# A change to a kernel

A Trainium2 kernel in Tile. Each change is traced through the code before it is run; then its result is given, and at the end why.

## The inputs

From the reference program:

~~~python
D_MODEL = 1024
BATCH = 1
SEQ = 1024
DEPTH = 1
N_HEADS = 8
HEAD_DIM = 64
ATTN_WIDTH = N_HEADS * HEAD_DIM
IDX_HEADS = 8
IDX_DIM = 64
TOPK_MAX = 256
Q_BLOCK = 64
POOL_WIDTH = D_MODEL - ATTN_WIDTH
POOL_WINDOWS = (2, 4, 8, 16)
N_POOL_GROUPS = len(POOL_WINDOWS)
POOL_GROUP_DIM = POOL_WIDTH // N_POOL_GROUPS
D_FF = -(-8 * D_MODEL // (3 * 256)) * 256
ROPE_THETA = 10000.0
LN_EPS = 1e-5
ALPHA = (2.0 * DEPTH) ** 0.25
BETA = (8.0 * DEPTH) ** -0.25
N_MOD = 6
IN_SPLITS = (ATTN_WIDTH, ATTN_WIDTH, ATTN_WIDTH, POOL_WIDTH,
             IDX_HEADS * IDX_DIM, IDX_DIM, IDX_HEADS)
W_IN_COLS = sum(IN_SPLITS)
kernel_name = "hymba_dsa_pool_deepnorm_adaln"
_drawn_inputs = setup_inputs
def setup_inputs(seed: int = 0) -> dict:
    key = jax.random.key(seed)
    ks = jax.random.split(key, 16)
    f32 = jnp.float32
    x = jax.random.normal(ks[0], (BATCH, SEQ, D_MODEL), f32)
    c = jax.random.normal(ks[1], (BATCH, D_MODEL), f32)
    w_mod = jax.random.normal(ks[2], (DEPTH, D_MODEL, N_MOD * D_MODEL), f32) * (0.5 * D_MODEL ** -0.5)
    b_mod = 0.02 * jax.random.normal(ks[3], (DEPTH, N_MOD * D_MODEL), f32)
    col_scale = np.concatenate([
        np.full(ATTN_WIDTH, 1.0), np.full(ATTN_WIDTH, 1.0),
        np.full(ATTN_WIDTH, BETA), np.full(POOL_WIDTH, BETA),
        np.full(IDX_HEADS * IDX_DIM, 1.0), np.full(IDX_DIM, 1.0), np.full(IDX_HEADS, 1.0)
    ]).astype(np.float32) * (D_MODEL ** -0.5)
    w_in = jax.random.normal(ks[4], (DEPTH, D_MODEL, W_IN_COLS), f32) * jnp.asarray(col_scale)
    w_pool = jax.random.normal(ks[5], (DEPTH, N_POOL_GROUPS, POOL_GROUP_DIM, POOL_GROUP_DIM), f32) * (POOL_GROUP_DIM ** -0.5)
    pool_scale = 1.0 + 0.1 * jax.random.normal(ks[6], (DEPTH, POOL_WIDTH), f32)
    w_o = jax.random.normal(ks[7], (DEPTH, D_MODEL, D_MODEL), f32) * (BETA * D_MODEL ** -0.5)
    ln1_g = 1.0 + 0.02 * jax.random.normal(ks[8], (DEPTH, D_MODEL), f32)
    ln1_b = 0.02 * jax.random.normal(ks[9], (DEPTH, D_MODEL), f32)
    w_gate = jax.random.normal(ks[10], (DEPTH, D_MODEL, D_FF), f32) * (D_MODEL ** -0.5)
    w_up = jax.random.normal(ks[11], (DEPTH, D_MODEL, D_FF), f32) * (BETA * D_MODEL ** -0.5)
    w_down = jax.random.normal(ks[12], (DEPTH, D_FF, D_MODEL), f32) * (BETA * D_FF ** -0.5)
    ln2_g = 1.0 + 0.02 * jax.random.normal(ks[13], (DEPTH, D_MODEL), f32)
    ln2_b = 0.02 * jax.random.normal(ks[14], (DEPTH, D_MODEL), f32)
    return {"x": x, "c": c, "w_mod": w_mod, "b_mod": b_mod, "w_in": w_in,
            "w_pool": w_pool, "pool_scale": pool_scale, "w_o": w_o,
            "ln1_g": ln1_g, "ln1_b": ln1_b, "w_gate": w_gate, "w_up": w_up,
            "w_down": w_down, "ln2_g": ln2_g, "ln2_b": ln2_b}
def setup_inputs(seed=0):
    import zlib
    import numpy as np
    out = dict(_drawn_inputs(seed))
    spreads = {}
    factors = {'b_mod': 8.0,
     'pool_scale': 8.0,
     'ln1_g': 8.841,
     'ln1_b': 8.357,
     'ln2_g': 7.54,
     'ln2_b': 7.87}
    for name, (base, spread) in spreads.items():
        noise = np.random.default_rng([zlib.crc32(name.encode()), seed]).standard_normal(out[name].shape)
        drawn = base * np.exp(spread * noise) if base else spread * noise
        out[name] = __import__('jax').numpy.asarray(drawn.astype(out[name].dtype))
    for name, factor in factors.items():
        out[name] = (out[name] * factor).astype(out[name].dtype)
    return out
~~~

## The kernel

This version passes the check below.

~~~python
import math
from contextlib import ExitStack
import numpy as np
import concourse.bass as bass
import concourse.tile as tile
from concourse import mybir
from concourse.masks import make_identity
from concourse._compat import with_exitstack
F32 = mybir.dt.float32
F32R = mybir.dt.float32r
I32 = mybir.dt.int32
I16 = mybir.dt.int16
U16 = mybir.dt.uint16
BF16 = mybir.dt.bfloat16
AF = mybir.ActivationFunctionType
ALU = mybir.AluOpType
P = 128
S = 1024
D = 1024
NT = S // P
KT = D // P
NH = 8
HD = 64
TOPK = 256
FF = 2816
NFT = FF // P
ALPHA = 2.0 ** 0.25
LN_EPS = 1e-5
WINDOWS = (2, 4, 8, 16)
BIG = 1.0e30
NEG = -3.0e38
NOT_TAKEN = -(2.0 ** 100)
STEP_A = 4.4
STEP_D = 2.6
GROUP_US = 6.0
UNIT_US = 4.0
def f_(ap):
    return ap.bitcast(F32)
@with_exitstack
def decoder_layer_kernel(
    ctx: ExitStack,
    tc: tile.TileContext,
    x_in, xT_in, c_in, cs_in, cnt_in, crow_in, wma_in, wmc_in, wmg_in, bcol_in, bg_in,
    wiq_in, wikw_in, wu_in, wq_in, wk_in, wv_in, wpool_in, pscale_in, wo_in,
    lncol_in, ln_in, wg_in, wup_in, wd_in, out, dbg=None,
):
    nc = tc.nc
    V, A, G, T, SP = nc.vector, nc.scalar, nc.gpsimd, nc.tensor, nc.sync
    area, at = {}, (nc.sbuf_base + 31) // 32 * 32
    for nm_, words in (("H", 16384), ("W", 8192), ("K", 8192), ("V", 8192), ("X", 8640), ("R", 3072),
                       ("G", 1024), ("T", 2048), ("C", 1280)):
        area[nm_] = at
        at += 4 * words
    nc.alloc_sbuf_tensor("arena", [P, (at - nc.sbuf_base) // 4], F32)
    ps2 = ctx.enter_context(tc.tile_pool(name="ps2", bufs=2, space=bass.MemoryType.PSUM))
    ps1 = ctx.enter_context(tc.tile_pool(name="ps1", bufs=4, space=bass.MemoryType.PSUM))
    def buf(where, off, n, name, dt=F32):
        return nc.alloc_sbuf_tensor_at(f"{name}_{where}{off}", [P, n], dt, offset=area[where] + 4 * off).ap()
    n_ps = [0]
    def psA(nm="pa"):
        n_ps[0] += 1
        return ps1.tile([P, 512], F32, tag="ps1", name=f"{nm}_{n_ps[0]}")
    def psB(nm="pb"):
        n_ps[0] += 1
        return ps2.tile([P, 1024], F32, tag="ps2", name=f"{nm}_{n_ps[0]}")
    def dump(name, ap, r=False):
        if dbg is not None and name in dbg:
            SP.dma_start(dbg[name], ap)
    hT = [buf("H", k * 2048, 2048, "hT", F32R) for k in range(KT)]
    WS = [buf("W", k * 2048, 2048, "ws", F32R) for k in range(4)]
    RAW = [buf("R", i * 1024, 1024, "raw") for i in range(3)]
    GR = buf("G", 0, 1024, "gr")
    XS = buf("X", 0, 4224, "score")
    C = buf("C", 0, 768, "const")
    att, atm = buf("C", 768, 256, "att"), buf("C", 1024, 256, "atm")
    co = [0]
    def const(n):
        a = C[:, co[0] : co[0] + n]
        co[0] += n
        assert co[0] <= 768
        return a
    ccol = const(8)
    silc = const(8)
    bcol = const(32)
    SP.dma_start(ccol, c_in)
    ident = const(128)
    make_identity(nc, ident)
    ones = const(128)
    G.memset(ones, 1.0)
    cmask = const(256)
    G.memset(cmask, 0.0)
    G.affine_select(cmask[:, 128:256], cmask[:, 128:256], pattern=[[-1, P]], compare_op=ALU.is_ge,
                    fill=-BIG, base=0, channel_multiplier=1)
    lnc = const(16)
    m1 = const(16)
    m2 = const(16)
    h2c = const(16)
    wq8 = const(64)
    pscale = const(4)
    cnt = const(64)
    n_raw = [0]
    def raw_slot():
        n_raw[0] += 1
        return RAW[(n_raw[0] - 1) % 3]
    def split(dst, raw, n, lo_eng=None):
        A.activation(dst[:, 0:n], raw, AF.Copy)
        (lo_eng or V).tensor_tensor(dst[:, n : 2 * n], raw, f_(dst[:, 0:n]), ALU.subtract)
    def load_w(dst, src, lo_eng=None):
        raw = raw_slot()
        SP.dma_start(raw, src)
        split(dst, raw, 1024, lo_eng)
    def hh(k, lo, t0, n):
        b = 1024 if lo else 0
        return hT[k][:, b + t0 : b + t0 + n]
    def ww(k, lo, c0, n):
        b = (1024 if lo else 0) + (k % 2) * 512
        return WS[k // 2][:, b + c0 : b + c0 + n]
    SPLITS = ((0, 0), (0, 1), (1, 0))
    def mm_k(ps, lhs, rhs, ks):
        for k in ks:
            for m, (a, b) in enumerate(SPLITS):
                T.matmul(ps, lhs(k, a), rhs(k, b), start=(k == 0 and m == 0), stop=(k == KT - 1 and m == 2))
    ikst = buf("V", 4608, 1024, "ikst")
    wik = buf("K", 0, 1152, "wik", F32R)
    wmr = [buf("K", 2048 + i * 2048, 2048, "wm") for i in range(3)]
    xtr = [buf("V", i * 1024, 1024, "xt") for i in range(7)]
    wik_raw = buf("X", 5248, 576, "wikraw")
    srow = buf("X", 4224, 1024, "srow")
    SP.dma_start(srow, crow_in.to_broadcast([P, 1024]))
    A.activation(srow, srow, AF.Silu)
    psq = {}
    pb0, pb1 = psB("iq"), psB("iq")
    psq[2], psq[3] = pb0[:, 0:512], pb0[:, 512:1024]
    psq[4], psq[5] = pb1[:, 0:512], pb1[:, 512:1024]
    psq[6] = psA("iq")
    psk = [psA("ik"), psA("ik")]
    def wikk(k, lo):
        b = (576 if lo else 0) + k * 72
        return wik[:, b : b + 72]
    def dot(wm, col):
        V.tensor_tensor_reduce(wm, wm, srow, 1.0, 0.0, ALU.mult, ALU.add, col)
    for j in range(KT):
        wm = wmr[j % 3]
        for hf in range(2):
            SP.dma_start(wm[:, hf * 1024 : (hf + 1) * 1024], wma_in[j][:, hf * 1024 : (hf + 1) * 1024])
        xt = xtr[j % 7]
        SP.dma_start(xt, xT_in[j])
        if j == 0:
            SP.dma_start(bcol, bcol_in)
        if j % 2 == 0:
            raw_iq = raw_slot()
            SP.dma_start(raw_iq, wiq_in[j // 2])
        if j == 0:
            SP.dma_start(wik_raw, wikw_in)
        mj = m1[:, 2 * j : 2 * j + 2]
        for hf in range(2):
            dot(wm[:, hf * 1024 : (hf + 1) * 1024], mj[:, hf : hf + 1])
        V.tensor_tensor(mj, mj, bcol[:, 2 * j : 2 * j + 2], ALU.add)
        V.tensor_scalar(mj[:, 0:1], mj[:, 0:1], 1.0, None, ALU.add)
        A.activation(hT[j][:, 0:1024], xt, AF.Identity, bias=mj[:, 1:2], scale=mj[:, 0:1])
        V.tensor_scalar(xt, xt, mj[:, 0:1], mj[:, 1:2], ALU.mult, ALU.add)
        V.tensor_tensor(hT[j][:, 1024:2048], xt, f_(hT[j][:, 0:1024]), ALU.subtract)
        if j % 2 == 0:
            split(WS[j // 2], raw_iq, 1024, G)
        if j == 0:
            split(wik, wik_raw, 576)
        for t in range(2, 7):
            mm_k(psq[t], lambda k, a: hh(k, a, t * P, P), lambda k, b: ww(k, b, 0, 512), [j])
        for c in range(2):
            mm_k(psk[c][0:72, :], lambda k, b: wikk(k, b), lambda k, a: hh(k, a, c * 512, 512), [j])
    dump("m1", m1)
    cs = GR
    SP.dma_start(cs, cs_in)
    csv = cs.rearrange("p (t two d) -> p t two d", two=2, d=64)
    V.tensor_scalar(silc, ccol, -1.0, None, ALU.mult)
    A.activation(silc, silc, AF.Exp)
    V.tensor_scalar(silc, silc, 1.0, None, ALU.add)
    V.reciprocal(silc, silc)
    V.tensor_tensor(silc, silc, ccol, ALU.mult)
    def rope(eng, dst, tmp, src, cosv, sinv):
        sv = src.rearrange("p n (two d) -> p n two d", two=2)
        tv = tmp.rearrange("p n (two d) -> p n two d", two=2)
        s4 = sinv.rearrange("p n (two d) -> p n two d", two=2)
        eng.tensor_tensor(tv, sv[:, :, ::-1, :], s4, ALU.mult)
        eng.tensor_tensor(dst, src, cosv, ALU.mult)
        eng.tensor_tensor(dst, dst, tmp, ALU.add)
    def bc(ap, n):
        return ap.unsqueeze(1).to_broadcast([P, n, 64])
    v3 = lambda ap: ap.rearrange("p (n d) -> p n d", d=64)
    def rope_tok(eng, raw, tmp, t):
        rope(eng, v3(raw), v3(tmp), v3(raw), bc(csv[:, t, 0, :], 8), bc(csv[:, t, 1, :], 8))
    iqraw = buf("V", 0, 3072, "iqraw")
    iqtmp = buf("V", 3072, 512, "iqtmp")
    ql2 = buf("V", 3584, 1024, "ql", F32R)
    rbr = buf("V", 5632, 1536, "rope")
    q_d = tc.dram_tile([NT, P, 512], F32, name="q_d")
    pool_d = tc.dram_tile([4, P, S], F32, name="pool_d")
    ptmp = buf("C", 768, 512, "ptmp")
    n_rb = [0]
    def rope_pool(t, pp):
        raw = rbr[:, (n_rb[0] % 3) * 512 : (n_rb[0] % 3) * 512 + 512]
        n_rb[0] += 1
        A.activation(raw, pp, AF.Copy)
        rope_tok(G, raw, ptmp, t)
        return raw
    def proj_pieces(t, w0=0):
        pp = psA("pj")
        def piece(k0):
            return lambda: mm_k(pp, lambda k, a: hh(k, a, t * P, P), lambda k, b: ww(k, b, 0, 512), [k0, k0 + 1])
        return pp, [piece(k0) for k0 in range(0, KT, 2)]
    q_spill = []
    raws = {}
    def q_evac(t, pp):
        q_spill.append((t, rope_pool(t, pp)))
    def q_flush(keep):
        while len(q_spill) > keep:
            t, raw = q_spill.pop(0)
            SP.dma_start(q_d[t], raw)
    def iq_take(i):
        A.activation(iqraw[:, (i - 2) * 512 : (i - 1) * 512], psq[i], AF.Copy)
    def iq_raw(i):
        return iqraw[:, (i - 2) * 512 : (i - 1) * 512]
    pp7, pcs7 = proj_pieces(7)
    psq[7] = pp7
    macc = buf("X", 5504, 1024, "modacc")
    MRING = [buf("T", 0, 1024, "modraw"), buf("T", 1024, 1024, "modraw"), buf("X", 6528, 1024, "modraw"),
             buf("V", 7168, 1024, "modraw")]
    n_m = [0]
    def mring():
        n_m[0] += 1
        return MRING[n_m[0] % 4]
    def gate_acc(row, acc, ring, ahead):
        slots = []
        def load(k):
            if k < KT:
                wm = ring()
                SP.dma_start(wm, wmg_in[row, k])
                slots.append(wm)
        for k in range(ahead):
            load(k)
        for k in range(KT):
            load(k + ahead)
            if k == 0:
                V.tensor_scalar(acc, slots[k], silc[:, 0:1], None, ALU.mult)
            else:
                V.scalar_tensor_tensor(acc, slots[k], silc[:, k : k + 1], acc, ALU.mult, ALU.add)
            yield
    def mods():
        SP.dma_start(lnc, lncol_in)
        slots = []
        def load(u):
            if u < 16:
                wm = mring()
                SP.dma_start(wm, wmc_in[u // 8, u % 8])
                slots.append(wm)
        for u in range(3):
            load(u)
        for u in range(16):
            load(u + 3)
            dot(slots[u], m2[:, u : u + 1])
            yield
        V.tensor_tensor(m2, m2, bcol[:, 16:32], ALU.add)
        V.scalar_tensor_tensor(h2c[:, 0:8], m2[:, 8:16], 1.0, lnc[:, 0:8], ALU.add, ALU.mult)
        V.scalar_tensor_tensor(h2c[:, 8:16], m2[:, 8:16], 1.0, lnc[:, 8:16], ALU.add, ALU.mult)
        V.tensor_tensor(h2c[:, 8:16], h2c[:, 8:16], m2[:, 0:8], ALU.add)
        yield from gate_acc(0, macc, mring, 3)
    mod_steps = mods()
    for kp in range(3):
        raws[kp] = raw_slot()
        SP.dma_start(raws[kp], wq_in[kp])
    for _ in range(4):
        next(mod_steps)
    pcs7[0]()
    pcs7[1]()
    for c in range(2):
        A.activation(ikst[0:72, c * 512 : (c + 1) * 512], psk[c][0:72, :], AF.Copy)
    pk = [psA("ikt"), psA("ikt")]
    for t in range(NT):
        T.transpose(pk[t // 4][:, (t % 4) * 128 : (t % 4) * 128 + 72], ikst[0:72, t * P : (t + 1) * P], ident[0:72, 0:72])
    pcs7[2]()
    pcs7[3]()
    iq_take(2)
    ikr = buf("X", 5248, 512, "ikr")
    ikt = buf("X", 5760, 512, "ikt")
    for c in range(2):
        pv = pk[c].rearrange("p (t d) -> p t d", d=128)
        rope(V, v3(ikr)[:, c * 4 : c * 4 + 4], v3(ikt)[:, c * 4 : c * 4 + 4], pv[:, :, 0:64],
             csv[:, c * 4 : c * 4 + 4, 0, :], csv[:, c * 4 : c * 4 + 4, 1, :])
        V.tensor_scalar(wq8.rearrange("p (t h) -> p t h", h=8)[:, c * 4 : c * 4 + 4, :], pv[:, :, 64:72],
                        float(np.float32(8.0 ** -0.5)), None, ALU.mult)
    rope_tok(V, iq_raw(2), iqtmp, 2)
    for _ in range(8):
        next(mod_steps)
    for kp in range(3):
        split(WS[kp], raws[kp], 1024, V if kp == 1 else G)
    raws[3] = raw_slot()
    SP.dma_start(raws[3], wq_in[3])
    for i in range(3, 7):
        iq_take(i)
    split(WS[3], raws[3], 1024)
    iq_take(7)
    for i in range(3, NT):
        rope_tok(G, iq_raw(i), ptmp, i)
    qpend = []
    pp, pcs = proj_pieces(0)
    pcs[0]()
    pcs[1]()
    ikE = buf("K", 2048, 1024, "ikE", F32R)
    ikO = buf("K", 3072, 1024, "ikO", F32R)
    qa2 = buf("K", 0, 2048, "qa", F32R)
    rrr = buf("K", 4096, 4096, "relu")
    def q_transpose(src):
        pt = psA("qT")
        for pr in range(4):
            T.transpose(pt[:, pr * P : (pr + 1) * P], src[:, pr * P : (pr + 1) * P], ident)
        return pt
    def q_operands(pt, qa, ql):
        pv = pt.rearrange("p (r t) -> p r t", t=P)
        qv = qa.rearrange("p (r e t) -> p r e t", e=2, t=P)
        A.activation(qv[0:64, :, 0, :], pv[0:64], AF.Copy)
        A.activation(qv[64:128, :, 1, :], pv[64:128], AF.Copy)
        A.activation(qv[64:128, :, 0, :], pv[0:64], AF.Copy)
        A.activation(qv[0:64, :, 1, :], pv[64:128], AF.Copy)
        lv = ql.rearrange("p (r t) -> p r t", t=P)
        V.tensor_tensor(lv[0:64], pv[0:64], f_(qv[0:64, :, 0, :]), ALU.subtract)
        V.tensor_tensor(lv[64:128], pv[64:128], f_(qv[64:128, :, 1, :]), ALU.subtract)
    def chunks(n):
        return [(c, min(512, n - c)) for c in range(0, n, 512)]
    def scores_pair(ps_e, ps_o, qa, ql, pr, kE, kO, n):
        for ps_, e, ks in ((ps_e, 0, kE), (ps_o, 1, kO)):
            for c0, w in chunks(n):
                T.matmul(ps_[:, c0 : c0 + w], qa[:, (2 * pr + e) * P : (2 * pr + e + 1) * P], ks[:, c0 : c0 + w],
                         start=True, stop=False)
        for c0, w in chunks(n):
            for ps_, e, ks in ((ps_e, 0, kE), (ps_o, 1, kO)):
                rows = slice(64 * e, 64 * e + 64)
                T.matmul(ps_[:, c0 : c0 + w], ql[rows, pr * P : (pr + 1) * P], ks[rows, c0 : c0 + w],
                         start=False, stop=True)
    pt2 = q_transpose(iq_raw(2))
    for c in range(2):
        pt = psA("ikT")
        for t in range(4):
            T.transpose(pt[0:64, t * P : (t + 1) * P], ikr[:, (c * 4 + t) * 64 : (c * 4 + t + 1) * 64], ident)
        cc = slice(c * 512, (c + 1) * 512)
        A.activation(ikE[0:64, cc], pt[0:64, :], AF.Copy)
        A.activation(ikO[64:128, cc], pt[0:64, :], AF.Copy)
        V.tensor_tensor(ikE[64:128, cc], pt[0:64, :], f_(ikE[0:64, cc]), ALU.subtract)
        V.tensor_tensor(ikO[0:64, cc], pt[0:64, :], f_(ikE[0:64, cc]), ALU.subtract)
    dump("ikr", ikr)
    dump("wq8", wq8)
    def iq_ops(i):
        return qa2[:, (i % 2) * 1024 : (i % 2) * 1024 + 1024], ql2[:, (i % 2) * 512 : (i % 2) * 512 + 512]
    q_operands(pt2, *iq_ops(2))
    pcs[2]()
    pcs[3]()
    qpend.append((0, pp))
    s_off, o = {}, 0
    for i in range(2, NT):
        s_off[i] = o
        o += P * (i + 1)
    assert o == 4224
    def score(i):
        return XS[:, s_off[i] : s_off[i] + P * (i + 1)]
    n_rr = [0]
    qt = [1, None, []]
    def q_piece():
        if not qt[2]:
            if qt[0] >= NT:
                return
            qt[1], qt[2] = proj_pieces(qt[0])
        qt[2].pop(0)()
        if not qt[2]:
            qpend.append((qt[0], qt[1]))
            qt[0] += 1
    for i in range(2, NT):
        n = P * (i + 1)
        qa, ql = iq_ops(i)
        sc = score(i)
        for pr in range(4):
            pe, po = psB("lg"), psB("lg")
            scores_pair(pe, po, qa, ql, pr, ikE, ikO, n)
            q_piece()
            if pr == 1 and i + 1 < NT:
                nxt = q_transpose(iq_raw(i + 1))
            for e, pp in ((0, pe), (1, po)):
                h = 2 * pr + e
                rr = rrr[:, (n_rr[0] % 4) * 1024 : (n_rr[0] % 4) * 1024 + n]
                n_rr[0] += 1
                A.activation(rr, pp[:, 0:n], AF.Relu, scale=0.125)
                w1 = wq8[:, i * 8 + h : i * 8 + h + 1]
                if h == 0:
                    V.tensor_scalar(sc, rr, w1, 0.0, ALU.mult, ALU.add)
                else:
                    V.scalar_tensor_tensor(sc, rr, w1, sc, ALU.mult, ALU.add)
            next(mod_steps, None)
            if pr == 1 and i + 1 < NT:
                q_operands(nxt, *iq_ops(i + 1))
            if pr == 2 and qpend:
                q_flush(1)
                q_evac(*qpend.pop(0))
        dg = sc[:, n - P : n]
        G.affine_select(dg, dg, pattern=[[-1, P]], compare_op=ALU.is_ge, fill=NEG, base=0, channel_multiplier=1)
        dump(f"score{i}", sc)
    keysA = {2: (0, 192), 3: (192, 256), 4: (448, 320), 5: (768, 384)}
    kA = buf("X", 4224, 1152, "keysA")
    kD = buf("T", 0, 960, "keysD")
    junkD = buf("T", 960, 512, "junkD").bitcast(BF16)
    junkA = buf("T", 1472, 384, "junkA").bitcast(BF16)
    colsA = buf("X", 5376, 128, "colsA")
    colsD = buf("X", 8576, 64, "colsD")
    keys = {i: kA[:, o : o + w].bitcast(I16) for i, (o, w) in keysA.items()}
    keys[6], keys[7] = kD[:, 0:448].bitcast(I16), kD[:, 448:960].bitcast(I16)
    biased = set()
    def bisect(tiles, cols, on_act, step):
        nt = len(tiles)
        col = lambda q: cols[:, q * 4 : q * 4 + nt]
        cntc, kp, sg, cand, pr, M, ng, th, ib, thr = (col(q) for q in range(10))
        kv = {i: keys[i] for i in tiles}
        one = lambda c, m: c[:, m : m + 1]
        for m, i in enumerate(tiles):
            V.tensor_scalar(junkD[:, 0 : P * (i + 1)], score(i), 0.0, 0.0, ALU.is_ge, ALU.add, accum_out=one(cntc, m))
            yield 1.2 * i / 7
        V.tensor_scalar(pr, cntc, float(TOPK), None, ALU.is_ge)
        V.tensor_scalar(sg, pr, 2.0, -1.0, ALU.mult, ALU.add)
        for m, i in enumerate(tiles):
            n = P * (i + 1)
            V.tensor_scalar(one(kp, m), one(pr, m), -float(2 * TOPK - 1 - n), -float(n - TOPK + 1), ALU.mult, ALU.add)
        for m, i in enumerate(tiles):
            sc = score(i)
            V.tensor_scalar(sc, sc, one(sg, m), None, ALU.mult)
            hv = sc.bitcast(I16).rearrange("p (n two) -> p n two", two=2)
            V.tensor_copy(kv[i], hv[:, :, 1])
            if on_act:
                V.tensor_scalar(one(thr, m), one(kp, m), -2.0, -float(P * (i + 1)), ALU.mult, ALU.add)
            yield 1.2 * i / 7
        def search_v(bits, base, low):
            V.memset(cand, float(1 << (bits - 1)))
            for b in range(bits - 1, -1, -1):
                for m, i in enumerate(tiles):
                    dt = U16 if low else I16
                    V.tensor_scalar(junkD[:, 0 : P * (i + 1)].bitcast(dt), kv[i].bitcast(dt), one(cand, m), one(base, m),
                                    ALU.is_ge, ALU.add, accum_out=one(cntc, m))
                yield 0.0
                V.tensor_scalar(pr, cntc, 0.0, float(1 << b), ALU.is_ge, ALU.mult)
                off = -float(1 << (b - 1)) if b > 0 else -1.0
                V.scalar_tensor_tensor(cand, pr, off, cand, ALU.add, ALU.add)
                yield step
        def search_a(bits, low):
            V.memset(cand, 0.5 - float(1 << (bits - 1)))
            for b in range(bits - 1, -1, -1):
                for m, i in enumerate(tiles):
                    A.activation(junkA[:, 0 : P * (i + 1)], kv[i].bitcast(U16 if low else I16), AF.Sign, bias=one(cand, m),
                                 accum_out=one(cntc, m))
                yield 0.6 * step
                V.tensor_tensor(pr, cntc, thr, ALU.is_ge)
                V.tensor_scalar(pr, pr, -float(1 << b), float(1 << (b - 1)) if b > 0 else 1.0, ALU.mult, ALU.add)
                V.tensor_tensor(cand, cand, pr, ALU.add)
                yield 0.4 * step
            V.tensor_scalar(cand, cand, -1.0, 0.5, ALU.mult, ALU.add)
        yield from (search_a(15, False) if on_act else search_v(15, kp, False))
        V.tensor_copy(M, cand)
        for m, i in enumerate(tiles):
            V.tensor_scalar(junkD[:, 0 : P * (i + 1)].bitcast(I16), kv[i], one(M, m), one(kp, m), ALU.is_gt, ALU.add,
                            accum_out=one(ng, m))
            lv = score(i).bitcast(U16).rearrange("p (n two) -> p n two", two=2)
            V.scalar_tensor_tensor(kv[i].bitcast(U16), kv[i], one(M, m), lv[:, :, 0], ALU.is_equal, ALU.mult)
            if on_act:
                V.tensor_scalar(one(thr, m), one(ng, m), -2.0, -float(P * (i + 1)), ALU.mult, ALU.add)
            yield 1.8 * i / 7
        yield from (search_a(16, True) if on_act else search_v(16, ng, True))
        V.tensor_copy(ib.bitcast(I32), M)
        V.tensor_scalar(ib.bitcast(I32), ib.bitcast(I32), 16, None, ALU.logical_shift_left)
        V.tensor_copy(th.bitcast(I32), cand)
        V.tensor_tensor(th.bitcast(I32), th.bitcast(I32), ib.bitcast(I32), ALU.bitwise_or)
        V.tensor_tensor(M, th, sg, ALU.mult)
        for m, i in enumerate(tiles):
            n = P * (i + 1)
            sc = score(i)
            T1 = one(M, m)
            eq, lt = kv[i].bitcast(BF16), junkD[:, 0:n]
            V.tensor_scalar(sc, sc, one(sg, m), None, ALU.mult)
            V.tensor_scalar(eq, sc, T1, None, ALU.is_equal)
            V.tensor_scalar(lt, sc, T1, float(TOPK - n), ALU.is_lt, ALU.add, accum_out=one(ng, m))
            V.tensor_scalar(sc, lt, NOT_TAKEN, None, ALU.mult)
            V.tensor_scalar(one(ng, m), one(ng, m), -0.5, None, ALU.add)
            yield 3.0 * i / 7
            V.tensor_tensor_scan(lt[:, ::-1], eq[:, ::-1], eq[:, ::-1], one(ng, m), ALU.add, ALU.bypass)
            V.scalar_tensor_tensor(eq, lt, 0.0, eq, ALU.is_lt, ALU.mult)
            yield 2.5 * i / 7
            V.scalar_tensor_tensor(sc, eq, NOT_TAKEN, sc, ALU.mult, ALU.add)
            dump(f"bias{i}", sc)
            biased.add(i)
            yield 1.2 * i / 7
    streams = [[1.0, bisect([4, 5], colsA[:, 0:64], True, STEP_A)], [2.0, bisect([2, 3], colsA[:, 64:128], True, STEP_A)],
               [0.0, bisect([7, 6], colsD, False, STEP_D)]]
    clock = [0.0]
    def advance():
        st = min(streams, key=lambda a: a[0])
        try:
            st[0] += next(st[1])
        except StopIteration:
            streams.remove(st)
    def need(i):
        while i not in biased:
            advance()
    def bg(us):
        clock[0] += us
        while streams and min(a[0] for a in streams) < clock[0]:
            advance()
    SP.dma_start(pscale, pscale_in)
    SP.dma_start(cnt, cnt_in)
    wps = buf("X", 7552, 1024, "wps", F32R)
    PADW = 1040
    ub = [buf("V", i * PADW, PADW, "ub") for i in range(3)]
    phi, plo = buf("V", 3120, 1024, "phi", F32R), buf("V", 4144, 1024, "plo", F32R)
    KR = buf("K", 0, 8192, "kr", F32R)
    VR = buf("V", 0, 8192, "vr", F32R)
    kst = KR.rearrange("p (h s) -> p h s", s=S)
    vst = VR.rearrange("p (t h two d) -> p t h two d", h=NH, two=2, d=HD)
    def u_mm(g, c):
        pp = psA("u")
        mm_k(pp, lambda k, b: ww(k, b, g * P, P), lambda k, a: hh(k, a, c * 512, 512), range(KT))
        return pp
    u_cur = {}
    def u_take(g, c, pp):
        own = ub[(0, 2, 0, 1)[g]]
        A.activation(own[:, 16 + c * 512 : 16 + (c + 1) * 512], pp, AF.Copy)
        if c == 0:
            return
        cur, via = own, ((1,), (0, 1), (2, 1, 2), (0, 2, 0, 2))[g]
        for s in range(g + 1):
            nxt = ub[via[s]]
            sh = 1 << s
            G.tensor_tensor(nxt[:, 16:PADW], cur[:, 16:PADW], cur[:, 16 - sh : PADW - sh], ALU.add)
            cur = nxt
        G.tensor_tensor(cur[:, 16:32], cur[:, 16:32], cnt[:, g * 16 : (g + 1) * 16], ALU.mult)
        u_cur[g] = cur, own
    def u_split(g):
        cur, own = u_cur[g]
        V.scalar_tensor_tensor(cur[:, 16:PADW], cur[:, 16:PADW], 1.0 / WINDOWS[g], own[:, 16:PADW], ALU.mult, ALU.subtract)
        A.activation(phi, cur[:, 16:PADW], AF.Copy)
        V.tensor_tensor(plo, cur[:, 16:PADW], f_(phi), ALU.subtract)
    def u_pool(g):
        pout = raw_slot()
        for c in range(2):
            po = psA("po")
            c0 = slice(c * 512, (c + 1) * 512)
            for n_, (wl, xs) in enumerate(((0, phi), (512, phi), (0, plo))):
                T.matmul(po, wps[:, wl + g * P : wl + (g + 1) * P], xs[:, c0], start=n_ == 0, stop=n_ == 2)
            A.activation(pout[:, c * 512 : (c + 1) * 512], po, AF.Copy, scale=pscale[:, g : g + 1])
        SP.dma_start(pool_d[g], pout)
        dump(f"pool{g}", pout)
    def k_transpose(t, raw):
        pt = psA("kT")
        for pr in range(4):
            T.transpose(pt[:, pr * P : (pr + 1) * P], raw[:, pr * P : (pr + 1) * P], ident)
        pv = pt.rearrange("p (r t) -> p r t", t=P)
        kv = kst[:, :, t * P : (t + 1) * P].rearrange("p (r e) t -> p r e t", e=2)
        A.activation(kv[0:64, :, 0, :], pv[0:64], AF.Copy)
        A.activation(kv[64:128, :, 1, :], pv[64:128], AF.Copy)
        V.tensor_tensor(kv[64:128, :, 0, :], pv[0:64], f_(kv[0:64, :, 0, :]), ALU.subtract)
        V.tensor_tensor(kv[0:64, :, 1, :], pv[64:128], f_(kv[64:128, :, 1, :]), ALU.subtract)
    def v_take(t, pp):
        A.activation(vst[:, t, :, 0, :], v3(pp), AF.Copy)
        V.tensor_tensor(vst[:, t, :, 1, :], v3(pp), f_(vst[:, t, :, 0, :]), ALU.subtract)
    def gate_fin(dst, acc, row, base):
        SP.dma_start(base, bg_in[row : row + 1, :].to_broadcast([P, 1024]))
        for c in range(2):
            pm = psA("gt")
            cc = slice(c * 512, (c + 1) * 512)
            T.matmul(pm, ones, acc[:, cc], start=True, stop=True)
            V.tensor_tensor(dst[:, cc], base[:, cc], pm, ALU.add)
    def w_loads(w_in):
        for kp in range(3):
            raws[kp] = raw_slot()
            SP.dma_start(raws[kp], w_in[kp])
    def w_splits(w_in):
        for kp in range(3):
            split(WS[kp], raws[kp], 1024, G if kp % 2 else V)
        raws[3] = raw_slot()
        SP.dma_start(raws[3], w_in[3])
        split(WS[3], raws[3], 1024, G)
    late = {}
    def at_(slot, f):
        late.setdefault(slot, []).append(f)
    while qt[2] or qt[0] < NT:
        q_piece()
    w_loads(wu_in)
    for i in range(3):
        G.memset(ub[i][:, 0:16], 0.0)
    w_splits(wu_in)
    while qpend:
        q_flush(1)
        q_evac(*qpend.pop(0))
    wp_raw = raw_slot()
    SP.dma_start(wp_raw[:, 0:512], wpool_in)
    split(wps, wp_raw[:, 0:512], 512)
    at_(1, lambda: q_flush(0))
    groups = [("u", g, c) for g in range(4) for c in range(2)] + [("k", t, 0) for t in range(NT)] + [("v", t, 0) for t in range(NT)]
    for n_, (kind, a, b) in enumerate(groups):
        if kind == "u":
            pp = u_mm(a, b)
            at_(n_ + 1, lambda a=a, b=b, pp=pp: u_take(a, b, pp))
            if b == 1:
                at_(n_ + 2, lambda a=a: u_split(a))
                at_(n_ + 4, lambda a=a: u_pool(a))
        elif kind == "k":
            pp, pcs = proj_pieces(a)
            for f in pcs:
                f()
            def take(t, pp, slot):
                raw = rope_pool(t, pp)
                at_(slot + 1, lambda: k_transpose(t, raw))
            at_(n_ + 1, lambda a=a, pp=pp, n_=n_: take(a, pp, n_ + 1))
        else:
            pp, pcs = proj_pieces(a)
            for f in pcs:
                f()
            at_(n_ + 1, lambda a=a, pp=pp: v_take(a, pp))
        if n_ == 6:
            w_loads(wk_in)
        if n_ == 7:
            w_splits(wk_in)
        if n_ == 14:
            w_loads(wv_in)
        if n_ == 15:
            w_splits(wv_in)
        for f in late.pop(n_, []):
            f()
        if n_ == 20:
            bgrow = buf("X", 6528, 1024, "bgrow")
            gate_fin(GR, macc, 0, bgrow)
        bg(GROUP_US)
    last = len(groups)
    stat = buf("X", 8448, 128, "stat")
    n_st = [0]
    def stat_cols(n):
        o = n_st[0]
        n_st[0] = (o + n) % 128 if o + n + n <= 128 else 0
        return stat[:, o : o + n]
    ptb = [buf("H", e * 4096, 4096, "pT", F32R) for e in (0, 1)]
    smr = buf("H", 8192, 4096, "sm")
    qabs = [buf("H", 12288 + i * 1536, 1536, "qab", F32R) for i in (0, 1)]
    qabw = [buf("W", i * 2048, 1536, "qab", F32R) for i in (0, 1)]
    def qab(i):
        b = {3: qabs, 2: qabw, 1: qabs}.get(i // 2)
        return b[i % 2] if b else VR[:, 4096 + (i % 2) * 1536 : 4096 + (i % 2) * 1536 + 1536]
    qops = {}
    def q_load(i):
        raw = raw_slot()[:, 0:512]
        SP.dma_start(raw, q_d[i])
        return raw
    def q_make(i, raw, pt=None):
        b = qab(i)
        qops[i] = (b[:, 0:1024], b[:, 1024:1536])
        q_operands(pt if pt is not None else q_transpose(raw), *qops[i])
    for s_ in (last, last + 1):
        if s_ == last:
            qr = {i: q_load(i) for i in (7, 6)}
            qp = {i: q_transpose(qr[i]) for i in (7, 6)}
        for f in late.pop(s_, []):
            f()
    assert not late, late
    for i in (7, 6):
        q_make(i, qr[i], qp[i])
    def cat_slot(g):
        return WS[g]
    units = [(g, pr, i) for g in (3, 2, 1, 0) for pr in range(4) for i in (2 * g + 1, 2 * g)]
    n_sp = [0]
    live = {}
    def u_scores(u):
        g, pr, i = u
        n = P * (i + 1)
        qa, ql = qops[i]
        pse, pso = psB("s"), psB("s")
        scores_pair(pse, pso, qa, ql, pr, kst[:, 2 * pr, :], kst[:, 2 * pr + 1, :], n)
        live[u] = [pse, pso]
    def u_exp(u):
        g, pr, i = u
        n = P * (i + 1)
        if i > 1:
            need(i)
        bias = cmask[:, 128:256] if i == 0 else cmask if i == 1 else score(i)
        o_ = []
        for pp in live[u]:
            o = (n_sp[0] % 4) * 1024
            n_sp[0] += 1
            sm = smr[:, o : o + n]
            st = stat_cols(2)
            V.tensor_tensor_reduce(sm, pp[:, 0:n], bias, -0.125, 3.0e38, ALU.add, ALU.min, st[:, 0:1])
            A.activation(sm, sm, AF.Exp, bias=st[:, 0:1], scale=-1.0, accum_out=st[:, 1:2])
            o_.append((sm, st))
        live[u] = o_
    def u_norm(u):
        for sm, st in live[u]:
            V.reciprocal(st[:, 1:2], st[:, 1:2])
        for sm, st in live[u]:
            G.tensor_scalar(sm, sm, st[:, 1:2], 0.0, ALU.mult, ALU.add)
    def u_trans(u):
        g, pr, i = u
        for e, (sm, st) in enumerate(live.pop(u)):
            pts = ptb[e].rearrange("p (two j q) -> p two j q", two=2, j=8)
            for j0 in range(0, i + 1, 4):
                m = min(4, i + 1 - j0)
                pt = psA("pT")
                for j in range(m):
                    T.transpose(pt[:, j * P : (j + 1) * P], sm[:, (j0 + j) * P : (j0 + j + 1) * P], ident)
                pv = pt[:, 0 : m * P].rearrange("p (j q) -> p j q", q=P)
                q0 = (i % 2) * P
                hi = pts[:, 0, j0 : j0 + m, q0 : q0 + P]
                lo = pts[:, 1, j0 : j0 + m, q0 : q0 + P]
                A.activation(hi, pv, AF.Copy)
                V.tensor_tensor(lo, pv, f_(hi), ALU.subtract)
    def pair_pv(g, pr):
        po = psA("o")
        J = 2 * g + 1
        for e in (0, 1):
            h = 2 * pr + e
            oo = po[:, e * 256 : (e + 1) * 256]
            pt = ptb[e].rearrange("p (two j q) -> p two j q", two=2, j=8)
            if J == 1:
                seq = [(0, 0, 0), (1, 0, P), (1, 1, P), (0, 1, 0)]
            else:
                seq = [(0, 0, 0)] + [(J, b, P) for b in (0, 1)] + [(0, 1, 0)] + [(j, b, 0) for j in range(1, J) for b in (0, 1)]
            for m, (j, b, q0) in enumerate(seq):
                T.matmul(oo[:, q0:256], VR[:, j * 1024 + h * 128 : j * 1024 + (h + 1) * 128], pt[:, b, j, q0:256],
                         start=(m == 0), stop=(m == len(seq) - 1))
        return po
    def pair_cat(g, pr, po):
        A.activation(atm[0:64, :], po[64:128, 0:256], AF.Copy)
        A.activation(atm[64:128, :], po[0:64, 256:512], AF.Copy)
        V.tensor_tensor(att[0:64, :], po[0:64, 0:256], atm[0:64, :], ALU.add)
        V.tensor_tensor(att[64:128, :], po[64:128, 256:512], atm[64:128, :], ALU.add)
        ca = cat_slot(g)
        G.tensor_scalar(ca[:, pr * 256 : (pr + 1) * 256], att, 1.0, 0.0, ALU.mult, ALU.add)
        G.tensor_tensor(ca[:, 1024 + pr * 256 : 1024 + (pr + 1) * 256], att, f_(ca[:, pr * 256 : (pr + 1) * 256]), ALU.subtract)
    WO = [VR[:, 2048:4096]] + [KR[:, q * 2048 : (q + 1) * 2048] for q in range(4)] + [VR[:, 4096:6144], VR[:, 6144:8192], VR[:, 0:2048]]
    wo_raw = {}
    def wo_load(k):
        wo_raw[k] = raw_slot()
        SP.dma_start(wo_raw[k], wo_in[k])
        G.tensor_tensor(wo_raw[k], wo_raw[k], GR, ALU.mult)
    def wo_split(k):
        split(WO[k], wo_raw[k], 1024)
    u_scores(units[0])
    u_exp(units[0])
    nu = len(units)
    for n_, u in enumerate(units):
        g, pr, i = u
        u_norm(u)
        if n_ + 1 < nu:
            u_scores(units[n_ + 1])
            u_exp(units[n_ + 1])
        po = None
        if i % 2 == 1 and n_ > 0:
            g_, pr_, _ = units[n_ - 1]
            po = (g_, pr_, pair_pv(g_, pr_))
        if po:
            pair_cat(*po)
        u_trans(u)
        if g > 0 and i % 2 == 0 and pr in (1, 2):
            t = 2 * (g - 1) + (1 if pr == 1 else 0)
            q_make(t, q_load(t))
        if g == 0 and n_ == nu - 7:
            wo_load(0)
        if g == 0 and n_ == nu - 5:
            wo_split(0)
            wo_load(1)
            wo_load(2)
        if n_ < nu - 8:
            bg(UNIT_US)
    bg(1e9)
    wo_split(1)
    wo_split(2)
    pair_cat(0, 3, pair_pv(0, 3))
    for k in range(3, KT):
        wo_load(k)
        wo_split(k)
    plt = buf("H", 0, 8192, "plT", F32R)
    plr = [buf("H", 8192 + q * 1024, 1024, "plraw") for q in range(4)]
    for q in range(4):
        SP.dma_start(plr[q], pool_d[q])
    XR = [buf("X", t * 1024, 1024, "res") for t in range(NT)]
    ORDER = [7, 6, 5, 4, 3, 2, 1, 0]
    for t in ORDER:
        SP.dma_start(XR[t], x_in[t * P : (t + 1) * P, :])
    for q in range(4):
        dst = plt.rearrange("p (g two k t) -> p g two k t", two=2, k=4, t=256)
        src = plr[q].rearrange("p (g t) -> p g t", t=256)
        A.activation(dst[:, :, 0, q, :], src, AF.Copy)
        V.tensor_tensor(dst[:, :, 1, q, :], src, f_(dst[:, :, 0, q, :]), ALU.subtract)
    def cat_op(k, lo, t):
        g, q0 = t // 2, (t % 2) * P
        if k < 4:
            b = lo * 1024 + k * 256 + q0
            return WS[g][:, b : b + P]
        b = g * 2048 + lo * 1024 + (k - 4) * 256 + q0
        return plt[:, b : b + P]
    def layer_norm_tile(z):
        c = stat_cols(24)
        st, mv, v = c[:, 0:12], c[:, 12:14], c[:, 14:15]
        y, a, nm = c[:, 15:16], c[:, 16:17], c[:, 17:18]
        for hf in range(2):
            V.bn_stats(st[:, hf * 6 : (hf + 1) * 6], z[:, hf * 512 : (hf + 1) * 512])
        V.bn_aggr(mv, st)
        V.tensor_scalar(v, mv[:, 1:2], LN_EPS, None, ALU.add)
        V.tensor_scalar(y.bitcast(I32), v.bitcast(I32), 1, None, ALU.logical_shift_right)
        V.tensor_scalar(y.bitcast(I32), y.bitcast(I32), -1.0, 1597463007.0, ALU.mult, ALU.add)
        for _ in range(4):
            V.scalar_tensor_tensor(a, y, v, y, ALU.mult, ALU.mult)
            V.tensor_scalar(a, a, -0.5, 1.5, ALU.mult, ALU.add)
            V.tensor_tensor(y, y, a, ALU.mult)
        V.scalar_tensor_tensor(nm, mv[:, 0:1], -1.0, y, ALU.mult, ALU.mult)
        A.activation(z, z, AF.Identity, bias=nm, scale=y)
    h2T = [buf("H", 0, 8192, "h2", F32R), buf("H", 8192, 8192, "h2", F32R)]
    def h2(k, lo, t0, n):
        b = k * 1024 + lo * 512 + t0 % 512
        return h2T[t0 // 512][:, b : b + n]
    def wo_mm(pp, t, k, c):
        for m, (a, b) in enumerate(SPLITS):
            T.matmul(pp, cat_op(k, a, t), WO[k][:, b * 1024 + c * 512 : b * 1024 + (c + 1) * 512],
                     start=(k == 0 and m == 0), stop=(k == KT - 1 and m == 2))
    def wo_evac(t, c, pp):
        z = XR[t][:, c * 512 : (c + 1) * 512]
        V.scalar_tensor_tensor(z, z, float(np.float32(ALPHA)), pp, ALU.mult, ALU.add)
    def make_h2(t):
        z = XR[t]
        tmp = RAW[2]
        hv = h2T[t // 4].rearrange("p (k two t) -> p k two t", two=2, t=512)
        tt = (t % 4) * P
        for c in range(2):
            pt = psA("xT")
            for k in range(4):
                T.transpose(pt[:, k * P : (k + 1) * P], z[:, (4 * c + k) * P : (4 * c + k + 1) * P], ident)
            for k in range(4):
                kk = 4 * c + k
                s_, b_ = h2c[:, kk : kk + 1], h2c[:, 8 + kk : 9 + kk]
                A.activation(h2(kk, 0, t * P, P), pt[:, k * P : (k + 1) * P], AF.Identity, bias=b_, scale=s_)
                V.tensor_scalar(tmp[:, kk * P : (kk + 1) * P], pt[:, k * P : (k + 1) * P], s_, b_, ALU.mult, ALU.add)
        V.tensor_tensor(hv[:, :, 1, tt : tt + P], tmp.rearrange("p (k t) -> p k t", t=P), f_(hv[:, :, 0, tt : tt + P]), ALU.subtract)
    n_g = [0]
    def g2_ring():
        n_g[0] += 1
        return RAW[n_g[0] % 2]
    first = {}
    pw = psB("wo")
    first[(7, 0)], first[(7, 1)] = pw[:, 0:512], pw[:, 512:1024]
    pw = psB("wo")
    first[(6, 0)], first[(6, 1)] = pw[:, 0:512], pw[:, 512:1024]
    first[(5, 0)], first[(5, 1)] = psA("wo"), psA("wo")
    for k in range(KT):
        for t in (7, 6, 5):
            for c in range(2):
                wo_mm(first[(t, c)], t, k, c)
    for t in (7, 6, 5):
        for c in range(2):
            wo_evac(t, c, first[(t, c)])
        layer_norm_tile(XR[t])
        dump(f"xn{t}", XR[t])
    g2 = gate_acc(1, GR, g2_ring, 1)
    ready = [7, 6, 5]
    for t in (4, 3, 2, 1, 0):
        ps_ = []
        for c in range(2):
            pp = psA("wo")
            for k in range(KT):
                wo_mm(pp, t, k, c)
            ps_.append(pp)
            if ready and ready[0] >= 4:
                make_h2(ready.pop(0))
        for c in range(2):
            wo_evac(t, c, ps_[c])
        layer_norm_tile(XR[t])
        dump(f"xn{t}", XR[t])
        ready.append(t)
        for _ in range(2):
            next(g2, None)
    tmpA = buf("C", 768, 512, "fftmp")
    TRr = [buf("T", 0, 2048, "gw0", F32R)]
    tmpr = [buf("T", q * 512, 512, "fftmp") for q in range(4)]
    def act_slot(f):
        return WS[f % 4]
    def wd_slot(f):
        return VR[:, (f % 4) * 2048 : (f % 4 + 1) * 2048]
    def gw_slot(f):
        return TRr[0] if f == 0 else KR[:, (f % 2) * 4096 : (f % 2) * 4096 + 2048]
    def uw_slot(f):
        return KR[:, (f % 2) * 4096 + 2048 : (f % 2) * 4096 + 4096]
    n_t = [0]
    def ff_mm(ps_, w_, c):
        for k in range(KT):
            for m, (a, b) in enumerate(SPLITS):
                T.matmul(ps_, w_[:, a * 1024 + k * P : a * 1024 + (k + 1) * P],
                         h2(k, b, c * 512, 512), start=(k == 0 and m == 0), stop=(k == KT - 1 and m == 2))
    def ff_act(f, c, pp):
        if n_t[0] < 2:
            tmp = tmpA
        else:
            tmp = tmpr[n_t[0] % 4]
        n_t[0] += 1
        A.activation(tmp, pp[:, 0:512], AF.Silu)
        V.tensor_tensor(tmp, tmp, pp[:, 512:1024], ALU.mult)
        sl = act_slot(f)
        hi, lo = sl[:, c * 512 : (c + 1) * 512], sl[:, 1024 + c * 512 : 1024 + (c + 1) * 512]
        A.activation(hi, tmp, AF.Copy)
        G.tensor_tensor(lo, tmp, f_(hi), ALU.subtract)
    def gate_up(f, c):
        pp = psB("gu")
        ff_mm(pp[:, 0:512], gw_slot(f), c)
        ff_mm(pp[:, 512:1024], uw_slot(f), c)
        ff_act(f, c, pp)
    def load_gu(f):
        load_w(gw_slot(f), wg_in[f], V)
        load_w(uw_slot(f), wup_in[f], V)
    def load_down(f):
        raw = raw_slot()
        SP.dma_start(raw, wd_in[f])
        G.tensor_tensor(raw, raw, GR, ALU.mult)
        split(wd_slot(f), raw, 1024)
    for _ in g2:
        pass
    load_w(gw_slot(0), wg_in[0], V)
    load_w(uw_slot(0), wup_in[0], V)
    make_h2(ready.pop(0))
    make_h2(ready.pop(0))
    pp = psB("gu")
    ff_mm(pp[:, 0:512], gw_slot(0), 1)
    make_h2(ready.pop(0))
    ff_mm(pp[:, 512:1024], uw_slot(0), 1)
    make_h2(ready.pop(0))
    ff_act(0, 1, pp)
    load_gu(1)
    gate_up(1, 1)
    brow = raw_slot()
    gate_fin(GR, GR, 1, brow)
    gate_up(0, 0)
    load_down(0)
    gate_up(1, 0)
    load_down(1)
    lnb = buf("W", 3 * 2048, 2048, "lnb")
    SP.dma_start(lnb, ln_in[0:1, :].to_broadcast([P, 2048]))
    for t in ORDER:
        V.tensor_tensor(XR[t], XR[t], lnb[:, 0:1024], ALU.mult)
        G.tensor_tensor(XR[t], XR[t], lnb[:, 1024:2048], ALU.add)
    def down(fs, init, fin):
        for t in ORDER:
            for c in range(2):
                pp = psA("dn")
                for fi, f in enumerate(fs):
                    for m, (a, b) in enumerate(SPLITS):
                        T.matmul(pp, act_slot(f)[:, a * 1024 + t * P : a * 1024 + (t + 1) * P],
                                 wd_slot(f)[:, b * 1024 + c * 512 : b * 1024 + (c + 1) * 512],
                                 start=(fi == 0 and m == 0), stop=(fi == len(fs) - 1 and m == 2))
                z = XR[t][:, c * 512 : (c + 1) * 512]
                if init:
                    V.scalar_tensor_tensor(z, z, float(np.float32(ALPHA)), pp, ALU.mult, ALU.add)
                else:
                    V.tensor_tensor(z, z, pp, ALU.add)
            if fin:
                z = XR[t]
                layer_norm_tile(z)
                V.tensor_tensor(z, z, lnb2[:, 0:1024], ALU.mult)
                G.tensor_tensor(z, z, lnb2[:, 1024:2048], ALU.add)
                SP.dma_start(out[t * P : (t + 1) * P, :], z)
    groups = [list(range(2 * i, 2 * i + 2)) for i in range(9)] + [[18, 19, 20, 21]]
    pend = [0, 1]
    for fs in groups[1:]:
        for f in fs:
            load_gu(f)
            gate_up(f, 1)
            gate_up(f, 0)
            load_down(f)
            if pend is not None:
                down(pend, pend[0] == 0, False)
                pend = None
        pend = fs
    lnb2 = buf("K", 0, 2048, "lnb2")
    SP.dma_start(lnb2, ln_in[1:2, :].to_broadcast([P, 2048]))
    down(pend, False, True)
def host_layout(inputs):
    a = {k: np.asarray(v) for k, v in inputs.items()}
    f = np.ascontiguousarray
    x = a["x"][0]
    wmod = a["w_mod"][0].reshape(8, P, 6, 8, P)
    wmt = a["w_mod"][0].T.reshape(6, 8, P, D)
    bmod = a["b_mod"][0].reshape(6, 8, P)
    win = a["w_in"][0]
    pos = np.arange(S, dtype=np.float32)
    ex = (-np.arange(0, HD, 2, dtype=np.float32) / np.float32(HD)).astype(np.float64)
    inv = (10000.0 ** ex).astype(np.float32)
    ang = (pos[:, None] * inv[None, :]).astype(np.float64)
    cos, sin = np.cos(ang).astype(np.float32), np.sin(ang).astype(np.float32)
    cs = np.concatenate([cos, cos, -sin, sin], axis=1)
    cnt = np.ones((4, 16), np.float32)
    for g, w in enumerate(WINDOWS):
        for t in range(16):
            cnt[g, t] = np.float32(w) / np.float32(min(t + 1, w))
    pair = lambda w: f(w.reshape(4, 2, P, 512).transpose(0, 2, 1, 3).reshape(4, P, 1024))
    return {
        "x": f(x),
        "xT": f(x.T.reshape(8, P, S)),
        "c": f(a["c"][0].reshape(8, P).T),
        "cs": f(cs.reshape(8, P, 128).transpose(1, 0, 2).reshape(P, 1024)),
        "cnt": f(np.broadcast_to(cnt.reshape(1, 64), (P, 64))),
        "crow": f(a["c"][0].reshape(1, D)),
        "wma": f(np.stack([wmt[1], wmt[0]], axis=2).reshape(8, P, 2048)),
        "wmc": f(wmt[3:5]),
        "wmg": f(np.stack([wmod[:, :, 2], wmod[:, :, 5]]).reshape(2, 8, P, 1024)),
        "bcol": f(np.concatenate([np.stack([bmod[1].T, bmod[0].T], axis=2).reshape(P, 16), bmod[3].T, bmod[4].T], axis=1)),
        "bg": f(np.stack([bmod[2].reshape(-1), bmod[5].reshape(-1)])),
        "wiq": pair(win[:, 2048:2560]),
        "wikw": f(win[:, 2560:2632].reshape(8, P, 72).transpose(1, 0, 2).reshape(P, 576)),
        "wu": pair(win[:, 1536:2048]),
        "wq": pair(win[:, 0:512]),
        "wk": pair(win[:, 512:1024]),
        "wv": pair(win[:, 1024:1536]),
        "wpool": f(a["w_pool"][0].transpose(1, 0, 2).reshape(P, 512)),
        "pscale": f(a["pool_scale"][0].reshape(4, P).T),
        "wo": f(a["w_o"][0].reshape(8, P, 1024)),
        "lncol": f(np.concatenate([a["ln1_g"][0].reshape(8, P).T, a["ln1_b"][0].reshape(8, P).T], axis=1)),
        "ln": f(np.stack([np.concatenate([a["ln1_g"][0], a["ln1_b"][0]]), np.concatenate([a["ln2_g"][0], a["ln2_b"][0]])])),
        "wg": f(a["w_gate"][0].reshape(8, P, NFT, P).transpose(2, 1, 0, 3).reshape(NFT, P, 1024)),
        "wup": f(a["w_up"][0].reshape(8, P, NFT, P).transpose(2, 1, 0, 3).reshape(NFT, P, 1024)),
        "wd": f(a["w_down"][0].reshape(NFT, P, 1024)),
    }
_INS = ["x", "xT", "c", "cs", "cnt", "crow", "wma", "wmc", "wmg", "bcol", "bg", "wiq", "wikw", "wu", "wq", "wk", "wv",
        "wpool", "pscale", "wo", "lncol", "ln", "wg", "wup", "wd"]
def kernel(**inputs):
    import concourse.bacc as _bacc
    import concourse.tile as _tile
    from concourse import mybir as _mybir
    from concourse.bass_utils import run_bass_kernel_spmd as _run
    nc = _bacc.Bacc("TRN2", target_bir_lowering=False, num_devices=1, dynamic_dma_scratch_size=1024)
    host = host_layout(inputs)
    arrays, args = {}, []
    for name in _INS:
        a = host[name]
        arrays[f"in_{name}_dram"] = a
        args.append(nc.dram_tensor(f"in_{name}_dram", a.shape, _mybir.dt.from_np(a.dtype), kind="ExternalInput").ap())
    args.append(nc.dram_tensor("out_0_dram", (S, D), _mybir.dt.float32, kind="ExternalOutput").ap())
    with _tile.TileContext(nc) as tc:
        decoder_layer_kernel(tc, *args)
    r = _run(nc, [arrays], core_ids=[0])
    return r.results[0]["out_0_dram"].reshape(1, S, D)
~~~

## The check

Each version is built for the chip and then run in the instruction-level simulator with its race detector on. The run must end, and the outputs must be finite and agree with the reference within bounds. A version can fail by a data race, a semaphore race, a deadlock, NaN or inf, wrong values, a read of memory that it has not written, or a refusal by the build. The simulator fills memory that was never written with NaN and refuses most reads of bytes that still belong to an earlier tile. Tile gives a tile its slot at its first write; tiles of one tag take their slots in the order in which the code first writes them, while other ready work may be reordered; a deadlock over slots is found when the kernel is built.

## Change 1, to the kernel above

~~~diff
--- before.py
+++ after.py
@@ -511,7 +511,7 @@
     SP.dma_start(cnt, cnt_in)
     wps = buf("X", 7552, 1024, "wps", F32R)
     PADW = 1040
-    ub = [buf("V", i * PADW, PADW, "ub") for i in range(3)]
+    ub = [buf("V", i * PADW, PADW, "ub") for i in range(3)] + [buf("V", 7152, PADW, "ub")]
     phi, plo = buf("V", 3120, 1024, "phi", F32R), buf("V", 4144, 1024, "plo", F32R)
     KR = buf("K", 0, 8192, "kr", F32R)
     VR = buf("V", 0, 8192, "vr", F32R)
@@ -527,11 +527,11 @@
         A.activation(own[:, 16 + c * 512 : 16 + (c + 1) * 512], pp, AF.Copy)
         if c == 0:
             return
-        cur, via = own, ((1,), (0, 1), (2, 1, 2), (0, 2, 0, 2))[g]
+        cur, via = own, ((1,), (3, 1), (3, 2, 3), (2, 0, 2, 0))[g]
         for s in range(g + 1):
             nxt = ub[via[s]]
             sh = 1 << s
-            G.tensor_tensor(nxt[:, 16:PADW], cur[:, 16:PADW], cur[:, 16 - sh : PADW - sh], ALU.add)
+            (G if s else V).tensor_tensor(nxt[:, 16:PADW], cur[:, 16:PADW], cur[:, 16 - sh : PADW - sh], ALU.add)
             cur = nxt
         G.tensor_tensor(cur[:, 16:32], cur[:, 16:32], cnt[:, g * 16 : (g + 1) * 16], ALU.mult)
         u_cur[g] = cur, own
@@ -586,7 +586,7 @@
     while qt[2] or qt[0] < NT:
         q_piece()
     w_loads(wu_in)
-    for i in range(3):
+    for i in range(4):
         G.memset(ub[i][:, 0:16], 0.0)
     w_splits(wu_in)
     while qpend:
~~~

### Trace

1. Hunks in order.
 - `ub` gains a fourth buffer, V words 7152 to 8191 (PADW 1040).
 - `via` becomes `((1,), (3, 1), (3, 2, 3), (2, 0, 2, 0))`, and the shift-1 add moves from G to V.
 - The pad memset loop runs over `range(4)`, adding `ub[3][:, 0:16]`, V words 7152 to 7167.

2. Does ub[3] fit? 7152 + 1040 = 8192, exactly the V area, so nothing spills into X. The address is 4-byte aligned. The new V add has both inputs in SBUF, starting at partition 0, F32, so the quadrant hang of VectorE does not arise.

3. What else lives at V 7152 to 8191?
 - `MRING[3]` is V 7168 to 8191.
 - `rbr = buf("V", 5632, 1536, "rope")` is V 5632 to 7167.
 - VR covers all of V, but `v_take` comes much later.
 The rope ring has three slots of 512: 5632, 6144 and 6656. Slot 2 ends at 7167, so its last 16 columns, 496 to 511, are exactly the pad of ub[3].

4. MRING[3] first. `mods()` yields 16 times for the dots and 8 times for the gate. 4 + 8 steps run before the score loop, and `next(mod_steps, None)` runs 24 more times there. The generator is exhausted before the u groups, so the 7168 part is free. That part closes.

5. Is rope slot 2 live when the memset is issued? Trace `n_rb`. Tile 0 is appended to `qpend` before the loop. Each i makes four `q_piece` calls; t=1 completes at i=2, pr=3, and t=6 at i=7, pr=3. The evacuation is at pr==2.
 - i=2: evac 0, slot 0, q_spill [0].
 - i=3: flush(1) keeps [0]; evac 1, slot 1, [0,1].
 - i=4: flush pops 0; evac 2, slot 2, [1,2].
 - i=7: flush pops 3; evac 5, 5 % 3 = 2, q_spill [4,5].
 After the loop, t=7 is projected and qpend is [6,7].

6. Now the next lines in code order: `w_loads(wu_in)`, then `for i in range(4): G.memset(ub[i][:, 0:16], 0.0)`, `w_splits(wu_in)`, and only then `while qpend: q_flush(1); q_evac(...)`. The first turn pops 4 and leaves [5], then evac 6. The second turn pops 5: `SP.dma_start(q_d[5], raw)` with raw = V 6656 to 7167. The memset precedes this DMA in the code and follows the rope of tile 5, so columns 496 to 511 of q for tile 5 are stored as zero.

7. Could ordering save it or turn it into a race? All these accesses are traced instructions on overlapping addresses. The kernel already reuses areas under other names, for example `ub[0]` over `iqraw`, so dependencies follow addresses in code order: rope write on G, memset on G, DMA read. Everything is ordered, hence no race, just a defined wrong value. The bytes are written and finite, so neither an unwritten read nor NaN arises.

8. Who consumes q_d[5]? `q_load(5)` at g=3, pr=1 (t = 2*(3-1)+1 = 5), then `q_transpose` and `q_operands`. Columns 496 to 511 are head 7, dims 48 to 63. Every query of tokens 640 to 767 loses 16 of 64 dims in head 7's logits. The q entries are of unit size, so the logits move by about half a unit after the 0.125 scale. Softmax weights over 256 keys then change by tens of percent, and that reaches `out` for 128 tokens through `wo`. The top-k choice uses the index heads and is unaffected.

9. Reverse hazard: does rope data dirty the pad before the adds read it? After the memset, evacs 6 and 7 use slots 0 and 1. The k tile 0 has n_rb=8, slot 2, taken at slot 9. ub[3] is used by g=1 (slot 4) and g=2 (slot 6), and read by `u_split(2)` at slot 7. The pad stays zero while needed.

10. New via sets. g=1: own 2, 2→3→1, split at slot 5; g=3's first write to ub[1] is at slot 7. g=2: own 0, 0→3→2→3; ub[2] was last read at slot 5. g=3: own 1, 1→2→0→2→0, slot 8; `u_split(2)` read ub[0] at slot 7. No add writes its own source and own survives each time, so pooling is right.

11. Weighing: the space, operand and pooling questions close; the q_d[5] clobber is certain on every schedule that respects the dependencies. The remaining doubt is only whether the bound tolerates one head of one tile being off. The kernel carries hi/lo splits throughout, and the `ln1_g` factor of 8.841 amplifies nothing away, so the error should exceed it. The forecast is finite but wrong values.

Verdict before the run: it gives wrong values (chance of passing: 6 in 100).

### Result

The version read memory that it had not written, or went out of bounds.

~~~text
RuntimeError: Attempt to read data for sbuf tensor rope_V5632_385 (id: 44) accessed memory that's potentially conflicting with
  - ub_V7152_1157 (line 58, id: 67)
~~~

## Trying a fix

Step 6 names this fault. The refused read of `rope_V5632_385` is `SP.dma_start(q_d[5], raw)`, on V 6656 to 7167. The first 16 words of `ub_V7152_1157`, 7152 to 7167, were claimed by the early memset. The pad must be zeroed after that DMA.

~~~diff
--- before.py
+++ after.py
@@ -587,5 +587,5 @@
         q_piece()
     w_loads(wu_in)
-    for i in range(4):
+    for i in range(3):
         G.memset(ub[i][:, 0:16], 0.0)
     w_splits(wu_in)
@@ -593,4 +593,5 @@
         q_flush(1)
         q_evac(*qpend.pop(0))
+    G.memset(ub[3][:, 0:16], 0.0)
     wp_raw = raw_slot()
     SP.dma_start(wp_raw[:, 0:512], wpool_in)
~~~

The second turn of the `qpend` loop issues the DMA of tile 5, so the moved memset follows the last query use of rope slot 2. Tiles 6 and 7 hold slots 0 and 1, below word 6656. Slot 2 returns at group slot 9, after `u_split(2)` at 7, the last read of `ub[3]`. The buffer rotation counts out cleanly; a hidden conflict in another area is the small remaining risk. Chance of passing: 92 in 100.

The patched version passed the check.

The patched version passed, though it was not run on a chip. This confirms that the early pad memset was the fault and cures it: q of tile 5 is stored whole, and the fourth buffer and the V add stay. The memset now waits for tile 5's store, an order that the shared words need. "The pad must be zeroed after that DMA" holds only while ring and buffer overlap; disjoint offsets would also do.

## Why change 1 failed

The rule comes from the message and the stated check: most reads of bytes last written under another tensor's name are refused. Before the change no `ub` buffer reached the rope ring, since the last word of `ub[2]` is 3119, so the pad memsets could stand ahead of the last stores of q.

On a chip, with the code order kept, q of tile 5 would be stored with 16 zeroed columns: head 7, dims 48 to 63, tokens 640 to 767. That is real damage (not run), beyond the checker's objection.

The trace in hindsight. Steps 3, 5 and 6 found the overlap, the slot and the late DMA, and their counts hold. Step 7 went wrong: "The bytes are written and finite, so neither an unwritten read nor NaN arises." It treated a read of foreign bytes as legal once they hold any value, although the check refuses it. Its comparison with `ub[0]` over `iqraw` also misleads: there the old name is not read after the new one writes, whereas here `raw` is. Setting the DMA's tensor name beside the last writer's name would have shown the refused read. Step 11 inherits the error: the bound was not the only remaining doubt, and the forecast of wrong values named the wrong kind of failure. Step 3 also leaves out `xtr[6]`, V 6144 to 7167, which covers the pad too but is last read long before the memset.

Step 8 describes what a chip would compute, but the simulator stops before any comparison. The remark in step 11 that the `ln1_g` factor "amplifies nothing away" is unsupported. Steps 9 and 10 recount correctly: `ub[3]` is last read at slot 7, and k tile 0 takes rope slot 2 at slot 9. The patched version relies on both.

To carry over. When a buffer is added at a fixed offset beside a ring, compare its first word with the ring's end. If they overlap, look for a read under the old name of bytes last written under the new one; this check refuses most such reads before any values are compared.
